# Opening projection: weight and input fetches issued ahead and kept in queue order, with the parameter loads re-spaced

A Trainium2 kernel in Tile, reviewed for correctness before it was run.

## The reference

~~~python
import math
import jax, jax.numpy as jnp
from jax import lax
import numpy as np
D_MODEL = 2048
BATCH = 1
SEQ = 256
DEPTH = 1
N_BRANCH = 4
BR_WIDTH = 512
LRU_BLOCKS = 8
LRU_BLOCK = BR_WIDTH // LRU_BLOCKS
LRU_CONV = 4
LRU_C = 8.0
ATT_GROUPS = ((128, 1), (512, 4), (2048, 16))
ATT_HEADS_PER_GROUP = 4
ATT_HEAD_DIM = BR_WIDTH // ATT_HEADS_PER_GROUP
ATT_HEADS = len(ATT_GROUPS) * ATT_HEADS_PER_GROUP
ATT_QKV = ATT_HEADS * ATT_HEAD_DIM
ATT_SPAN = 128
N_BUCKETS = 32
MAX_DISTANCE = 2048
NEG_INF = -1e30
RWKV_HEAD = 64
RWKV_HEADS = BR_WIDTH // RWKV_HEAD
DECAY_RANK = 64
ICLR_RANK = 64
RWKV_GN_EPS = 64e-5
RWKV_SHIFT_W = 3 * BR_WIDTH + DECAY_RANK + ICLR_RANK
CONF_KERNEL = 31
LN_EPS = 1e-5
ALPHA = (2.0 * DEPTH) ** 0.25
BETA = (8.0 * DEPTH) ** -0.25
IN_SPLITS = (
    BR_WIDTH, BR_WIDTH,
    ATT_QKV, ATT_QKV, ATT_QKV, BR_WIDTH,
    BR_WIDTH, BR_WIDTH, BR_WIDTH, DECAY_RANK, ICLR_RANK, BR_WIDTH,
    BR_WIDTH, BR_WIDTH, BR_WIDTH,
    N_BRANCH * D_MODEL,
)
D_IN = sum(IN_SPLITS)
kernel_name = 'hybrid_rglru_dilattn_rwkv7_conformer_deepnorm'
def _layernorm(x, g, b, eps=LN_EPS):
    xf = x.astype(jnp.float32)
    mu = xf.mean(-1, keepdims=True)
    var = jnp.square(xf - mu).mean(-1, keepdims=True)
    return ((xf - mu) * lax.rsqrt(var + eps) * g + b).astype(x.dtype)
def _causal_depthwise_conv(x, w, b):
    width, ch = w.shape
    y = lax.conv_general_dilated(x, w[:, None, :], window_strides=(1,), padding=[(width - 1, 0)],
                                 dimension_numbers=('NWC', 'WIO', 'NWC'), feature_group_count=ch)
    return y + b
def _linear_scan(a, b):
    def op(c1, c2):
        a1, b1 = c1
        a2, b2 = c2
        return a1 * a2, a2 * b1 + b2
    _, h = lax.associative_scan(op, (a, b), axis=1)
    return h
def _rwkv7_scan(r, w, k, v, a, b):
    bsz, _, nh, n = r.shape
    def step(state, inp):
        r_t, w_t, k_t, v_t, a_t, b_t = inp
        sa = jnp.einsum('bhij,bhj->bhi', state, a_t)
        state = state * w_t[:, :, None, :] + sa[..., :, None] * b_t[:, :, None, :] + v_t[..., :, None] * k_t[:, :, None, :]
        return state, jnp.einsum('bhij,bhj->bhi', state, r_t)
    xs = tuple(jnp.moveaxis(t, 1, 0) for t in (r, w, k, v, a, b))
    s0 = jnp.zeros((bsz, nh, n, n), jnp.float32)
    _, ys = lax.scan(step, s0, xs)
    return jnp.moveaxis(ys, 0, 1)
def _t5_bucket(dist):
    max_exact = N_BUCKETS // 2
    large = max_exact + (np.log(np.maximum(dist, 1) / max_exact) / math.log(MAX_DISTANCE / max_exact)
                         * (N_BUCKETS - max_exact)).astype(np.int32)
    large = np.minimum(large, N_BUCKETS - 1)
    return np.where(dist < max_exact, dist, large).astype(np.int32)
def _group_bias(table, dilation):
    qi = np.arange(ATT_SPAN)[:, None]
    kj = np.arange(2 * ATT_SPAN)[None, :]
    dist = qi + ATT_SPAN - kj
    valid = (dist >= 0) & (dist <= ATT_SPAN)
    bucket = _t5_bucket(np.clip(dist, 0, ATT_SPAN) * dilation)
    bias = jnp.where(valid[..., None], table[bucket].astype(jnp.float32), NEG_INF)
    return jnp.transpose(bias, (0, 2, 1))
def _dilated_window_attention(q, k, v, bias, dilation):
    bsz, s, h, dh = q.shape
    m_rows = s // dilation
    nb = -(-m_rows // ATT_SPAN)
    mp = nb * ATT_SPAN
    def to_res(t):
        t = jnp.transpose(t.reshape(bsz, m_rows, dilation, h, dh), (0, 2, 1, 3, 4))
        t = jnp.pad(t, ((0, 0), (0, 0), (0, mp - m_rows), (0, 0), (0, 0)))
        return t.reshape(bsz, dilation, nb, ATT_SPAN, h, dh)
    def with_prev(t):
        prev = jnp.pad(t, ((0, 0), (0, 0), (1, 0), (0, 0), (0, 0), (0, 0)))[:, :, :-1]
        return jnp.concatenate([prev, t], axis=3)
    qb = to_res(q).astype(jnp.float32)
    kw = with_prev(to_res(k)).astype(jnp.float32)
    vw = with_prev(to_res(v)).astype(jnp.float32)
    logits = jnp.einsum('brnqhd,brnkhd->brnqhk', qb, kw) * (dh ** -0.5) + bias
    first = (np.arange(nb)[:, None] == 0) & (np.arange(2 * ATT_SPAN)[None, :] < ATT_SPAN)
    logits = jnp.where(first[:, None, None, :], NEG_INF, logits)
    m = logits.max(-1)
    p = jnp.exp(logits - m[..., None])
    den = p.sum(-1)
    o = jnp.einsum('brnqhk,brnkhd->brnqhd', p, vw) / den[..., None]
    def from_res(t):
        t = t.reshape((bsz, dilation, mp) + t.shape[4:])[:, :, :m_rows]
        t = jnp.moveaxis(t, 1, 2)
        return t.reshape((bsz, s) + t.shape[3:])
    return from_res(o), from_res(m), from_res(den)
def _hybrid_layer(x, rel_bias, w_in, b_in, lru_conv_w, lru_conv_b, lru_gate_a_w, lru_gate_a_b,
                  lru_gate_x_w, lru_gate_x_b, lru_lambda, rwkv_mu, rwkv_w0, rwkv_w_up, rwkv_a0, rwkv_a_up,
                  rwkv_k_k, rwkv_k_a, rwkv_r_k, rwkv_gn_g, rwkv_gn_b, conf_dw_w, conf_dw_b, conf_ln_g,
                  conf_ln_b, w_br, w_out, ln_g, ln_b):
    bsz, s, _ = x.shape
    dt = x.dtype
    f32 = jnp.float32
    split_points = np.cumsum(IN_SPLITS)[:-1].tolist()
    h = jnp.einsum('bsd,de->bse', x, w_in) + b_in
    (a_x, a_gate, q, k, v, b_gate, c_r, c_k, c_v, c_wd, c_ad, c_gate,
     d_val, d_glu, d_gate, merge_logits) = jnp.split(h, split_points, axis=-1)
    u = _causal_depthwise_conv(a_x, lru_conv_w, lru_conv_b)
    ub = u.reshape(bsz, s, LRU_BLOCKS, LRU_BLOCK)
    gate_r = jax.nn.sigmoid(jnp.einsum('bsgi,gij->bsgj', ub, lru_gate_a_w).reshape(bsz, s, BR_WIDTH) + lru_gate_a_b)
    gate_i = jax.nn.sigmoid(jnp.einsum('bsgi,gij->bsgj', ub, lru_gate_x_w).reshape(bsz, s, BR_WIDTH) + lru_gate_x_b)
    log_a = -LRU_C * gate_r.astype(f32) * jax.nn.softplus(-lru_lambda.astype(f32))
    a_t = jnp.exp(log_a)
    mult = jnp.sqrt(-jnp.expm1(2.0 * log_a))
    y_a = _linear_scan(a_t, mult * (gate_i * u).astype(f32)).astype(dt)
    qh = q.reshape(bsz, s, ATT_HEADS, ATT_HEAD_DIM)
    kh = k.reshape(bsz, s, ATT_HEADS, ATT_HEAD_DIM)
    vh = v.reshape(bsz, s, ATT_HEADS, ATT_HEAD_DIM)
    outs, maxes, dens = [], [], []
    for g, (window, dil) in enumerate(ATT_GROUPS):
        hs = slice(g * ATT_HEADS_PER_GROUP, (g + 1) * ATT_HEADS_PER_GROUP)
        bias = _group_bias(rel_bias[:, hs], dil)
        o_g, m_g, s_g = _dilated_window_attention(qh[:, :, hs], kh[:, :, hs], vh[:, :, hs], bias, dil)
        outs.append(o_g)
        maxes.append(m_g)
        dens.append(s_g)
    m_all = jnp.stack(maxes)
    wts = jnp.exp(m_all - m_all.max(0)) * jnp.stack(dens)
    y_b = (wts[..., None] * jnp.stack(outs)).sum(0) / wts.sum(0)[..., None]
    y_b = y_b.reshape(bsz, s, BR_WIDTH).astype(dt)
    c_in = jnp.concatenate([c_r, c_k, c_v, c_wd, c_ad], axis=-1)
    c_prev = jnp.pad(c_in, ((0, 0), (1, 0), (0, 0)))[:, :-1]
    c_in = c_in + rwkv_mu * (c_prev - c_in)
    r, kx, vv, wd, ad = jnp.split(c_in, [BR_WIDTH, 2 * BR_WIDTH, 3 * BR_WIDTH, 3 * BR_WIDTH + DECAY_RANK], axis=-1)
    w_log = -jax.nn.softplus(-(rwkv_w0 + jnp.tanh(wd) @ rwkv_w_up).astype(f32)) - 0.5
    decay = jnp.exp(-jnp.exp(w_log))
    a_icl = jax.nn.sigmoid((rwkv_a0 + ad @ rwkv_a_up).astype(f32))
    def heads(t):
        return t.reshape(bsz, s, RWKV_HEADS, RWKV_HEAD)
    kxf = kx.astype(f32)
    kk = heads(kxf * rwkv_k_k)
    kk = kk / jnp.maximum(jnp.sqrt(jnp.sum(kk * kk, -1, keepdims=True)), 1e-12)
    kc = heads(kxf * (1.0 + (a_icl - 1.0) * rwkv_k_a))
    rh = heads(r.astype(f32))
    vf = heads(vv.astype(f32))
    wy = _rwkv7_scan(rh, heads(decay), kc, vf, -kk, kk * heads(a_icl))
    mu = wy.mean(-1, keepdims=True)
    var = jnp.square(wy - mu).mean(-1, keepdims=True)
    wy = ((wy - mu) * lax.rsqrt(var + RWKV_GN_EPS)).reshape(bsz, s, BR_WIDTH) * rwkv_gn_g + rwkv_gn_b
    bonus = jnp.sum(rh * kc * rwkv_r_k, -1, keepdims=True) * vf
    y_c = (wy + bonus.reshape(bsz, s, BR_WIDTH)).astype(dt)
    cu = d_val * jax.nn.sigmoid(d_glu)
    cu = _causal_depthwise_conv(cu, conf_dw_w, conf_dw_b)
    y_d = jax.nn.silu(_layernorm(cu, conf_ln_g, conf_ln_b))
    merge_g = jax.nn.sigmoid(merge_logits).reshape(bsz, s, N_BRANCH, D_MODEL)
    ys = (y_a, y_b, y_c, y_d)
    gates = (a_gate, b_gate, c_gate, d_gate)
    mixed = jnp.zeros_like(x)
    for n in range(N_BRANCH):
        mixed = mixed + merge_g[:, :, n] * jnp.einsum('bsc,cd->bsd', ys[n] * jax.nn.silu(gates[n]), w_br[n])
    out = jnp.einsum('bsd,de->bse', mixed, w_out)
    return _layernorm(ALPHA * x + out, ln_g, ln_b)
def setup_inputs(seed: int = 0) -> dict:
    key = jax.random.key(seed)
    ks = jax.random.split(key, 32)
    f32 = jnp.float32
    def nrm(k, shape, scale):
        return jax.random.normal(k, shape, f32) * scale
    def unif(k, shape, lo, hi):
        return jax.random.uniform(k, shape, f32, lo, hi)
    a_target = unif(ks[10], (DEPTH, BR_WIDTH), 0.9, 0.999)
    s_lam = a_target ** (1.0 / LRU_C)
    return {
        'x': nrm(ks[0], (BATCH, SEQ, D_MODEL), 1.0),
        'att_rel_bias': nrm(ks[1], (N_BUCKETS, ATT_HEADS), 0.1),
        'w_in': nrm(ks[2], (DEPTH, D_MODEL, D_IN), D_MODEL ** -0.5),
        'b_in': nrm(ks[3], (DEPTH, D_IN), 0.02),
        'lru_conv_w': nrm(ks[4], (DEPTH, LRU_CONV, BR_WIDTH), LRU_CONV ** -0.5),
        'lru_conv_b': nrm(ks[5], (DEPTH, BR_WIDTH), 0.02),
        'lru_gate_a_w': nrm(ks[6], (DEPTH, LRU_BLOCKS, LRU_BLOCK, LRU_BLOCK), LRU_BLOCK ** -0.5),
        'lru_gate_a_b': nrm(ks[7], (DEPTH, BR_WIDTH), 0.02),
        'lru_gate_x_w': nrm(ks[8], (DEPTH, LRU_BLOCKS, LRU_BLOCK, LRU_BLOCK), LRU_BLOCK ** -0.5),
        'lru_gate_x_b': nrm(ks[9], (DEPTH, BR_WIDTH), 0.02),
        'lru_lambda': jnp.log(s_lam) - jnp.log1p(-s_lam),
        'rwkv_mu': unif(ks[11], (DEPTH, RWKV_SHIFT_W), 0.0, 1.0),
        'rwkv_w0': jnp.linspace(-6.5, -1.5, BR_WIDTH, dtype=f32)[None, :] + nrm(ks[12], (DEPTH, BR_WIDTH), 0.1),
        'rwkv_w_up': nrm(ks[13], (DEPTH, DECAY_RANK, BR_WIDTH), 0.5 * DECAY_RANK ** -0.5),
        'rwkv_a0': nrm(ks[14], (DEPTH, BR_WIDTH), 0.1),
        'rwkv_a_up': nrm(ks[15], (DEPTH, ICLR_RANK, BR_WIDTH), 0.5 * ICLR_RANK ** -0.5),
        'rwkv_k_k': 0.85 + nrm(ks[16], (DEPTH, BR_WIDTH), 0.02),
        'rwkv_k_a': 1.0 + nrm(ks[17], (DEPTH, BR_WIDTH), 0.02),
        'rwkv_r_k': nrm(ks[18], (DEPTH, RWKV_HEADS, RWKV_HEAD), 0.1),
        'rwkv_gn_g': 1.0 + nrm(ks[19], (DEPTH, BR_WIDTH), 0.02),
        'rwkv_gn_b': nrm(ks[20], (DEPTH, BR_WIDTH), 0.02),
        'conf_dw_w': nrm(ks[21], (DEPTH, CONF_KERNEL, BR_WIDTH), CONF_KERNEL ** -0.5),
        'conf_dw_b': nrm(ks[22], (DEPTH, BR_WIDTH), 0.02),
        'conf_ln_g': 1.0 + nrm(ks[23], (DEPTH, BR_WIDTH), 0.02),
        'conf_ln_b': nrm(ks[24], (DEPTH, BR_WIDTH), 0.02),
        'w_br': nrm(ks[25], (DEPTH, N_BRANCH, BR_WIDTH, D_MODEL), BR_WIDTH ** -0.5),
        'w_out': nrm(ks[26], (DEPTH, D_MODEL, D_MODEL), BETA * D_MODEL ** -0.5),
        'ln_g': 1.0 + nrm(ks[27], (DEPTH, D_MODEL), 0.02),
        'ln_b': nrm(ks[28], (DEPTH, D_MODEL), 0.02),
    }
def reference(x, att_rel_bias, w_in, b_in, lru_conv_w, lru_conv_b, lru_gate_a_w, lru_gate_a_b,
              lru_gate_x_w, lru_gate_x_b, lru_lambda, rwkv_mu, rwkv_w0, rwkv_w_up, rwkv_a0, rwkv_a_up,
              rwkv_k_k, rwkv_k_a, rwkv_r_k, rwkv_gn_g, rwkv_gn_b, conf_dw_w, conf_dw_b, conf_ln_g,
              conf_ln_b, w_br, w_out, ln_g, ln_b):
    for l in range(DEPTH):
        x = _hybrid_layer(x, att_rel_bias, w_in[l], b_in[l], lru_conv_w[l], lru_conv_b[l], lru_gate_a_w[l],
                          lru_gate_a_b[l], lru_gate_x_w[l], lru_gate_x_b[l], lru_lambda[l], rwkv_mu[l],
                          rwkv_w0[l], rwkv_w_up[l], rwkv_a0[l], rwkv_a_up[l], rwkv_k_k[l], rwkv_k_a[l],
                          rwkv_r_k[l], rwkv_gn_g[l], rwkv_gn_b[l], conf_dw_w[l], conf_dw_b[l], conf_ln_g[l],
                          conf_ln_b[l], w_br[l], w_out[l], ln_g[l], ln_b[l])
    return x
_first_inputs = setup_inputs
def setup_inputs(seed=0):
    import zlib
    import numpy as np
    out = dict(_first_inputs(seed))
    spreads = {}
    factors = {'att_rel_bias': 200.0,
     'b_in': 3.774,
     'lru_conv_b': 35.864,
     'lru_gate_a_b': 200.0,
     'lru_gate_x_b': 200.0,
     'rwkv_w_up': 8.0,
     'rwkv_a0': 8.0,
     'rwkv_k_k': 200.0,
     'rwkv_k_a': 88.811,
     'rwkv_gn_g': 149.785,
     'rwkv_gn_b': 144.715,
     'conf_dw_b': 8.0,
     'conf_ln_g': 200.0,
     'conf_ln_b': 200.0,
     'ln_g': 22.539,
     'ln_b': 21.833,
     'lru_gate_a_w': 30.312,
     'lru_lambda': 26.872,
     'lru_conv_w': 8.0,
     'lru_gate_x_w': 8.0}
    for name, (base, spread) in spreads.items():
        noise = np.random.default_rng([zlib.crc32(name.encode()), seed]).standard_normal(out[name].shape)
        drawn = base * np.exp(spread * noise) if base else spread * noise
        out[name] = __import__('jax').numpy.asarray(drawn.astype(out[name].dtype))
    for name, factor in factors.items():
        out[name] = (out[name] * factor).astype(out[name].dtype)
    return out
_narrow_inputs = setup_inputs
def setup_inputs(seed=0):
    out = dict(_narrow_inputs(seed))
    wider = {'att_rel_bias': 12.0,
     'rwkv_k_k': 8.55,
     'rwkv_k_a': 4.13,
     'rwkv_gn_g': 4.68,
     'rwkv_gn_b': 4.68,
     'conf_ln_g': 4.85,
     'conf_ln_b': 4.72,
     'ln_g': 3.17,
     'ln_b': 3.17}
    for name, times in wider.items():
        mean = out[name].mean()
        out[name] = (mean + times * (out[name] - mean)).astype(out[name].dtype)
    return out
_drawn_inputs = setup_inputs
def setup_inputs(seed=0):
    import zlib
    import numpy as np
    out = dict(_drawn_inputs(seed))
    spreads = {}
    factors = {}
    for name, (base, spread) in spreads.items():
        noise = np.random.default_rng([zlib.crc32(name.encode()), seed]).standard_normal(out[name].shape)
        drawn = base * np.exp(spread * noise) if base else spread * noise
        out[name] = __import__('jax').numpy.asarray(drawn.astype(out[name].dtype))
    for name, factor in factors.items():
        out[name] = (out[name] * factor).astype(out[name].dtype)
    return out
~~~

## The kernel before

This version passed the check below.

Parts that the change does not touch are left out, as marked.

~~~python
import math
from collections import deque
from contextlib import ExitStack
import numpy as np
import concourse.bass as bass
import concourse.tile as tile
from concourse import mybir
from concourse._compat import with_exitstack
F32 = mybir.dt.float32
F32R = mybir.dt.float32r
AF = mybir.ActivationFunctionType
ALU = mybir.AluOpType
AX = mybir.AxisListType
PSUM = bass.MemoryType.PSUM
DRAM = bass.MemoryType.DRAM
P = 128
T = 256
DM = 2048
KT = DM // P
KP = 2
BW = 512
NJ = BW // P
CH = 64
NCH = T // CH
ALPHA = 2.0 ** 0.25
DECAY = math.exp(-0.5)
NEG = -1e30
LRU_C = 8.0
AHEAD = 400
C_AX, C_AG, C_Q, C_K, C_V, C_BG = 0, 512, 1024, 2560, 4096, 5632
C_R, C_CK, C_CV, C_WA, C_CG = 6144, 6656, 7168, 7680, 7808
C_DV, C_DL, C_DG, C_M = 8320, 8832, 9344, 9856
PK_CONV, PK_CONVB, PK_GAB, PK_GXB, PK_LAM, PK_W0, PK_A0, PK_KK, PK_KA, PK_RK = 0, 4, 5, 6, 7, 8, 9, 10, 11, 12
PK_GNG, PK_GNB, PK_DWB, PK_CG, PK_CB, PK_DW = 13, 14, 15, 16, 17, 18
N_PK = 49
CS_ID, CS_MASK, CS_SCAN, CS_HS, CS_BLK, CS_ONE, CS_X0 = 0, 128, 256, 512, 544, 672, 800
N_CS = 1312
DISTANCES = ((127, 1, 129), (3, 4, 64), (15, 16, 16))
N_HOT = 209
ONE_PASS = (0, 512), (512, 512)
TWO_PASS = (1536, 512), (1024, 512)
class Paced:
    def __init__(self, tc, engine):
        self.tc, self.engine, self.side = tc, engine, False
    def __getattr__(self, name):
        f = getattr(self.engine, name)
        def call(*a, **k):
            ins = f(*a, **k)
            if self.side:
                self.tc.keep_in_program_order(ins)
            return ins
        return call
@with_exitstack
def tile_hybrid(
    ctx, tc, x, x_t, w_in, b_col, b_row, pk, mu, gate_a, gate_x, w_up, rel, w_br, w_out, ln_g, ln_b,
    cst, bsel, hot, out,
):
    nc = tc.nc
    S, G, PE = nc.scalar, nc.gpsimd, nc.tensor
    V = Paced(tc, nc.vector)
    cp = ctx.enter_context(tc.tile_pool(name="cp", bufs=1))
    ap = ctx.enter_context(tc.tile_pool(name="ap", bufs=1))
    rp = ctx.enter_context(tc.tile_pool(name="rp", bufs=1))
    wp = ctx.enter_context(tc.tile_pool(name="wp", bufs=1))
    xp = ctx.enter_context(tc.tile_pool(name="xp", bufs=1))
    bp = ctx.enter_context(tc.tile_pool(name="bp", bufs=1))
    pss = ctx.enter_context(tc.tile_pool(name="pss", bufs=4, space=PSUM))
    psb = ctx.enter_context(tc.tile_pool(name="psb", bufs=4, space=PSUM))
    dp = ctx.enter_context(tc.tile_pool(name="dp", bufs=1, space=DRAM))
    def big(tag, bufs, name, dt=F32):
        pool = ap if tag in ("mx4", "tt") else xp if tag in ("yh", "yl") else bp
        return pool.tile([P, NJ, T], dt, tag=tag, name=name, bufs=bufs)
    def tt(name, dt=F32):
        return big("tt", 5, name, dt)
    def rk(name, dt=F32):
        return big("rk", 12, name, dt)
    def ra(name, shape, dt=F32):
        return bp.tile(shape, dt, tag="ra", name=name, bufs=6)
    def bank(name):
        return psb.tile([P, 512], F32, tag="pb", name=name)
    zero = bp.tile([P, 512], mybir.dt.bfloat16, tag="mg", name="zero", bufs=2)
    V.memset(zero, 0.0)
    idle = psb.tile([P, 512], F32, tag="pb", name="idle")
    for _ in range(9):
        PE.matmul(idle, zero[:, 0:P], zero, start=True, stop=True)
    xh = xp.tile([P, KT, T], F32R, tag="xh", name="xh")
    xl = xp.tile([P, KT, T], F32R, tag="xl", name="xl")
    xr = x_t.rearrange("(k p) t -> p k t", p=P)
    def load(t, src):
        tc.keep_in_program_order(nc.sync.dma_start(t, src))
    def load_x(k, n):
        xs = rk("xs")[:, 0:n, :]
        load(xs, xr[:, k : k + n, :])
        return xs
    def split_x(xs, k, n):
        V.tensor_copy(xh[:, k : k + n, :], xs)
        V.tensor_tensor(xl[:, k : k + n, :], xs, xh[:, k : k + n, :].bitcast(F32), op=ALU.subtract)
    bc = cp.tile([P, 141], F32, name="bc")
    cs = cp.tile([P, CS_BLK], F32, name="cs")
    sums = cp.tile([P, CS_X0 - CS_BLK], F32R, name="sums")
    pkt = cp.tile([P, NJ, N_PK], F32, name="pkt")
    mut = cp.tile([P, 13], F32, name="mut")
    upt = cp.tile([P, BW], F32, name="upt")
    bd = []
    def load_parameters():
        for _ in range(9):
            yield pause()
        load(bc, b_col)
        load(mut, mu)
        yield pause()
        load(pkt, pk)
        yield pause()
        load(upt, w_up)
        yield pause()
        load(cs, cst[:, 0:CS_BLK])
        t = rk("sums_f").rearrange("p a b -> p (a b)")[:, 0 : CS_X0 - CS_BLK]
        load(t, cst[:, CS_BLK:CS_X0])
        V.tensor_copy(sums, t)
        yield pause()
        blocks = rk("blocks")
        V.memset(blocks, 0.0)
        bd.extend((blocks[:, :, 0:P], blocks[:, :, P:T]))
        for t, src in zip(bd, (gate_a, gate_x)):
            s4 = src.rearrange("(j e) i o -> i j e o", e=2)
            load(t[0:64, :, 0:64], s4[:, :, 0, :])
            load(t[64:128, :, 64:128], s4[:, :, 1, :])
            yield pause()
    ident = cs[:, CS_ID : CS_ID + P]
    mask = cs[:, CS_MASK : CS_MASK + P]
    blk = sums[:, 0:P]
    ones = sums[:, P : 2 * P]
    scanm = cs[:, CS_SCAN : CS_SCAN + T]
    hsel = cs[:, CS_HS : CS_HS + 32]
    eps_ln = cp.tile([P, 1], F32, name="eps_ln")
    V.memset(eps_ln, 1e-5)
    eps_gn = cp.tile([P, 1], F32, name="eps_gn")
    V.memset(eps_gn, 64e-5)
    def col(i, j):
        return pkt[:, j, i : i + 1]
    def bcol(c):
        return bc[:, c // P : c // P + 1]
    side = deque()
    credit = [0.0]
    def pump(budget):
        V.side = True
        credit[0] = min(credit[0], 0.0) + budget
        while side and credit[0] > 0:
            try:
                cost = next(side[0])
                credit[0] -= cost
            except StopIteration:
                side.popleft()
        V.side = False
    def pause():
        credit[0] = 0.0
        return 1.0
    def drain():
        pump(1e12)
    def split(src, c0, n, k, nk, queue=None):
        if nk == 1:
            raw = rk("raw1").rearrange("p a b -> p (a b)")[:, 0:n].rearrange("p (k n) -> p k n", k=1)
        else:
            raw = rp.tile([P, nk, n], F32, tag="raw", name="raw", bufs=4)
        (queue or nc.sync).dma_start(raw, src[:, k : k + nk, c0 : c0 + n])
        h = wp.tile([P, nk, n], F32R, tag="wh", name="wh", bufs=3)
        l = wp.tile([P, nk, n], F32R, tag="wl", name="wl", bufs=3)
        with tc.high_priority(offset=AHEAD):
            S.copy(h, raw)
            V.tensor_tensor(l, raw, h.bitcast(F32), op=ALU.subtract)
        return h, l
    def pieces(nk, n):
        kn = KP * 512 // n
        return [(k, kn) for k in range(0, nk, kn)]
    w_in_r = w_in.rearrange("(k p) c -> p k c", p=P)
    w_br_r = w_br.rearrange("(k p) c -> p k c", p=P)
    w_out_r = w_out.rearrange("(k p) c -> p k c", p=P)
    def columns(n):
        ps = [pss.tile([P, 2, T], F32, tag="ps", name="ps") for _ in range((n // P + 1) // 2)]
        return [ps[j // 2][:, j % 2, :] for j in range(n // P)]
    def multiply(ps, h, l, k0, kn, nk, rh, rl, j0=0):
        for j in range(j0, len(ps)):
            for k in range(kn):
                kk = k0 + k
                for i, (w, r) in enumerate(((h, rh), (h, rl), (l, rh))):
                    PE.matmul(
                        ps[j],
                        w[:, k, (j - j0) * P : (j - j0 + 1) * P],
                        r[:, kk, :],
                        start=(kk == 0 and i == 0 and j % 2 == 0),
                        stop=(kk == nk - 1 and i == 2),
                        skip_group_check=True,
                    )
    def channel_major(src, nk, c0, n, rh, rl, budget):
        ps = columns(n)
        for k0, kn in pieces(nk, n):
            multiply(ps, *split(src, c0, n, k0, kn), k0, kn, nk, rh, rl)
            pump(budget * n * kn / (512 * KP))
        return ps
    def opening(cols, budget):
        pss_ = [columns(512) for _ in cols]
        for k0, kn in ((0, 1), (1, 1)) + tuple((k, KP) for k in range(2, KT, KP)):
            xs = load_x(k0, kn)
            for n, (c0, ps) in enumerate(zip(cols, pss_)):
                early = S if k0 < 2 and n == 0 else None
                if k0 == 0 and n == 0:
                    parts_ = [split(w_in_r, c0 + q * T, T, 0, 1, early) for q in range(2)]
                    split_x(xs, k0, kn)
                    for q, (h, l) in enumerate(parts_):
                        multiply(ps[0 : 2 * q + 2], h, l, 0, 1, KT, xh, xl, 2 * q)
                    continue
                h, l = split(w_in_r, c0, 512, k0, kn, early)
                if n == 0:
                    split_x(xs, k0, kn)
                multiply(ps, h, l, k0, kn, KT, xh, xl)
                pump(budget * kn / KP)
        return pss_
    def by_token(h, l):
        return [lambda k, t, a=a: a[:, k, t * P : (t + 1) * P] for a in (h, l)]
    def row(src):
        return src.rearrange("(o n) -> o n", o=1).partition_broadcast(P)
    def token_major(src, nk, c0, lh, ll, budget, n=512):
        ps = [pss.tile([P, 512], F32, tag="ps", name="ps") for _ in range(2)]
        for k0, kn in pieces(nk, n):
            h, l = split(src, c0, n, k0, kn)
            for t in range(2):
                for k in range(kn):
                    kk = k0 + k
                    for i, (a, w) in enumerate(((lh, h), (ll, h), (lh, l))):
                        PE.matmul(
                            ps[t][:, 0:n],
                            a(kk, t),
                            w[:, k, :],
                            start=(kk == 0 and i == 0),
                            stop=(kk == nk - 1 and i == 2),
                        )
            pump(budget * n * kn / (512 * KP))
        return ps
    BUD = 1300.0
    def proj(c0, n=512):
        return channel_major(w_in_r, KT, c0, n, xh, xl, BUD)
    def silu_gate(c0, name):
        ps = proj(c0)
        g = tt(name)
        for j in range(NJ):
            b = bcol(c0 + j * P)
            S.activation(g[:, j, :], ps[j], AF.Sigmoid, bias=b)
            V.scalar_tensor_tensor(g[:, j, :], ps[j], b, g[:, j, :], op0=ALU.add, op1=ALU.mult)
        return g
    def gated(y, g, name):
        h = big("yh", 1, name + "h", F32R)
        l = big("yl", 1, name + "l", F32R)
        V.tensor_tensor(g, y, g, op=ALU.mult)
        S.copy(h, g)
        V.tensor_tensor(l, g, h.bitcast(F32), op=ALU.subtract)
        return h, l
    def softplus_neg(res):
        lam = pkt[:, :, PK_LAM]
        t = [cp.tile([P, NJ], F32, name=f"sp{i}") for i in range(6)]
        na, u, s, s2, q, sp = t
        res.append(sp)
        yield 0
        V.tensor_scalar(na, lam, -1.0, None, op0=ALU.mult)
        V.tensor_tensor(na, na, lam, op=ALU.min)
        S.activation(u, na, AF.Exp)
        V.tensor_scalar(s, u, 2.0, None, op0=ALU.add)
        V.reciprocal(s, s)
        V.tensor_tensor(s, s, u, op=ALU.mult)
        V.tensor_tensor(s2, s, s, op=ALU.mult)
        V.memset(q, 1.0 / 17)
        for n in (15, 13, 11, 9, 7, 5, 3, 1):
            V.tensor_tensor(q, q, s2, op=ALU.mult)
            V.tensor_scalar(q, q, 1.0 / n, None, op0=ALU.add)
        V.tensor_tensor(q, q, s, op=ALU.mult)
        V.tensor_scalar(sp, lam, -1.0, 0.0, op0=ALU.mult, op1=ALU.max)
        V.scalar_tensor_tensor(sp, q, 2.0, sp, op0=ALU.mult, op1=ALU.add)
        V.tensor_scalar(sp, sp, LRU_C, None, op0=ALU.mult)
        yield 2500
    def pad_tile(name):
        return ap.tile([P, NJ, 288], F32, tag="pad", name=name, bufs=1)
    def lru(ax, sps, res):
        (sp8,) = sps
        u = tt("u")
        for j in range(NJ):
            V.tensor_scalar(u[:, j, :], ax[:, j, :], col(PK_CONV + 3, j), col(PK_CONVB, j), op0=ALU.mult, op1=ALU.add)
            for back in range(1, 4):
                o = u[:, j, back:T]
                V.scalar_tensor_tensor(o, ax[:, j, 0 : T - back], col(PK_CONV + 3 - back, j), o, op0=ALU.mult, op1=ALU.add)
            yield 1300
        th = tt("th")
        gi = tt("gi")
        for j in range(NJ):
            ps = bank("psg")
            PE.matmul(ps[:, 0:T], bd[0][:, j, :], u[:, j, :], start=True, stop=True)
            PE.matmul(ps[:, T:], bd[1][:, j, :], u[:, j, :], start=False, stop=True, skip_group_check=True)
            S.activation(th[:, j, :], ps[:, 0:T], AF.Sigmoid, bias=col(PK_GAB, j))
            S.activation(gi[:, j, :], ps[:, T:], AF.Sigmoid, bias=col(PK_GXB, j))
            yield 0
        rd = tt("rd")
        rs = tt("rs")
        for j in range(NJ):
            V.tensor_scalar(th[:, j, :], th[:, j, :], sp8[:, j : j + 1], None, op0=ALU.mult)
        yield 800
        S.activation(rd, th, AF.Exp, scale=-1.0)
        S.activation(th, th, AF.Tanh, scale=0.5)
        V.tensor_scalar(rd, rd, 0.5, 0.5, op0=ALU.mult, op1=ALU.add)
        V.scalar_tensor_tensor(rs, th, 1.0, rd, op0=ALU.add, op1=ALU.mult)
        yield 1700
        V.scalar_tensor_tensor(rd, rs, 2.0, rd, op0=ALU.subtract, op1=ALU.mult)
        yield 1100
        V.tensor_scalar(rs, th, 1e-33, None, op0=ALU.max)
        S.activation(rs, rs, AF.Sqrt)
        V.tensor_tensor(u, gi, u, op=ALU.mult)
        yield 1700
        V.scalar_tensor_tensor(th, th, 1e17, rs, op0=ALU.mult, op1=ALU.min)
        yield 1100
        V.scalar_tensor_tensor(th, th, -2.0, rd, op0=ALU.mult, op1=ALU.mult)
        yield 1100
        V.tensor_tensor(u, u, th, op=ALU.mult)
        yield 1100
        V.tensor_scalar(rd, rd, -2.0, -1.0, op0=ALU.mult, op1=ALU.add)
        yield 600
        y = gi
        for j in range(NJ):
            V.tensor_tensor_scan(y[:, j, :], rd[:, j, :], u[:, j, :], 0.0, ALU.mult, ALU.add)
        yield 1400
        res.append(y)
    def parts(src, alloc):
        h, l = alloc("sh", F32R), alloc("sl", F32R)
        S.copy(h, src)
        V.tensor_tensor(l, src, h.bitcast(F32), op=ALU.subtract)
        return h, l
    def total(ps, hl):
        for j in range(NJ):
            for i, r in enumerate(hl):
                PE.matmul(ps[:, 0:T], ones, r[:, j, :], start=(j == 0 and i == 0), stop=(j == NJ - 1 and i == 1))
    def conformer(cu, res):
        acc = tt("acc")
        for w in range(31):
            for j in range(NJ):
                if w == 0:
                    V.tensor_scalar(acc[:, j, :], cu[:, j, 0:T], col(PK_DW, j), col(PK_DWB, j), op0=ALU.mult, op1=ALU.add)
                else:
                    V.scalar_tensor_tensor(
                        acc[:, j, :], cu[:, j, w : w + T], col(PK_DW + w, j), acc[:, j, :], op0=ALU.mult, op1=ALU.add
                    )
                yield 400
        ps = bank("psm")
        total(ps, parts(acc, tt))
        mean = bp.tile([P, T], F32, tag="s1", name="mean", bufs=4)
        S.activation(mean, ps[:, 0:T], AF.Copy, scale=1.0 / BW)
        V.tensor_tensor(acc, acc, mean[:, None, :].to_broadcast([P, NJ, T]), op=ALU.subtract)
        sq = tt("csq")
        S.activation(sq, acc, AF.Square)
        yield 1100
        ps = bank("psv")
        total(ps, parts(sq, tt))
        rstd = bp.tile([P, T], F32, tag="s1", name="rstd", bufs=4)
        S.activation(rstd, ps[:, 0:T], AF.Sqrt, bias=eps_ln, scale=1.0 / BW)
        V.reciprocal(rstd, rstd)
        V.tensor_tensor(acc, acc, rstd[:, None, :].to_broadcast([P, NJ, T]), op=ALU.mult)
        yield 1500
        for j in range(NJ):
            S.activation(sq[:, j, :], acc[:, j, :], AF.Sigmoid, bias=col(PK_CB, j), scale=col(PK_CG, j))
            V.tensor_scalar(acc[:, j, :], acc[:, j, :], col(PK_CG, j), col(PK_CB, j), op0=ALU.mult, op1=ALU.add)
        V.tensor_tensor(acc, acc, sq, op=ALU.mult)
        yield 1900
        res.append(acc)
    def group_sum(hl, name):
        ps = [bank(name) for _ in range(2)]
        for j in range(NJ):
            for i, r in enumerate(hl):
                PE.matmul(
                    ps[j // 2][:, (j % 2) * T : (j % 2) * T + T],
                    blk,
                    r[:, j, :],
                    start=(j % 2 == 0 and i == 0),
                    stop=(i == 1),
                    skip_group_check=True,
                )
        return [p.rearrange("p (j t) -> p j t", j=2) for p in ps]
    def head_rsqrt(src, name, floor=None, eps=None, scale=1.0):
        sel = rk("sel").rearrange("p a b -> p (a b)")
        G.dma_start(sel[0:8, 0:512], bsel)
        selr = rk("selr", F32R).rearrange("p a b -> p (a b)")
        V.tensor_copy(selr[0:8, 0:512], sel[0:8, 0:512])
        ps = bank(name)
        for j in range(NJ):
            PE.matmul(ps[0:8, 0:T], hsel[:, j * 8 : j * 8 + 8], src[:, j, :], start=(j == 0), stop=(j == NJ - 1))
        r8 = sel[0:8, 512 : 512 + T]
        if floor is None:
            S.activation(r8, ps[0:8, 0:T], AF.Sqrt, bias=eps[0:8], scale=scale)
        else:
            V.tensor_scalar(r8, ps[0:8, 0:T], floor, None, op0=ALU.max)
            S.activation(r8, r8, AF.Sqrt)
        V.reciprocal(r8, r8)
        yield 2400
        h8, l8 = selr[0:8, 512 : 512 + T], selr[0:8, 512 + T : 512 + 2 * T]
        V.tensor_copy(h8, r8)
        V.tensor_tensor(l8, r8, h8.bitcast(F32), op=ALU.subtract)
        yield 600
        out = [bank(name) for _ in range(2)]
        for j in range(NJ):
            for i, r in enumerate((h8, l8)):
                PE.matmul(
                    out[j // 2][:, (j % 2) * T : (j % 2) * T + T],
                    selr[0:8, j * P : (j + 1) * P],
                    r,
                    start=(j % 2 == 0 and i == 0),
                    stop=(i == 1),
                    skip_group_check=True,
                )
        yield [p.rearrange("p (j t) -> p j t", j=2) for p in out]
    def half(a, h):
        return a[64 * h : 64 * h + 64]
    def rwkv(craw, cwa, res):
        rkv = []
        for n in range(3):
# ... lines 418 to 425 left out
            yield 1300
            rkv.append(d)
        r, kx, vv = rkv
        wa = bp.tile([P, T], F32, tag="s1", name="wa", bufs=4)
# ... lines 430 to 450 left out
        for ps in head_rsqrt(sq, "psn", floor=1e-24):
            if not isinstance(ps, list):
                yield ps
        for i in range(2):
# ... lines 455 to 486 left out
        for c in range(NCH):
# ... lines 488 to 492 left out
            yield 0
            wt.append(w)
        bh, kh = a, kc
        V.tensor_tensor(bh, bh, lc, op=ALU.mult)
        yield 1100
        V.tensor_tensor(kh, kh, lc, op=ALU.mult)
        pc = bp.tile([P, NJ, NCH], F32, tag="pc", name="pc", bufs=1)
# ... lines 500 to 502 left out
        scr1 = dp.tile([NCH, NJ, 2, CH, CH], F32, name="scr1")
        ab = []
        for c in range(NCH):
# ... lines 506 to 524 left out
            yield 1900
            ab.append(t)
        al = rk("al").rearrange("p a b -> p (a b)").rearrange("p (s t) -> p s t", s=32)
        s1 = scr1.rearrange("c j e s t -> (c j e) s t")
# ... lines 529 to 549 left out
        scr2 = dp.tile([2, 2, NCH * NJ, 2, 16, 32], F32, name="scr2")
        scr3 = dp.tile([2, NCH * NJ, 2, 32, 16], F32, name="scr3")
# ... lines 552 to 590 left out
        for m in range(2):
# ... lines 592 to 595 left out
            m8 = bp.tile([P, 2 * NJ], F32, tag="m8", name="m8", bufs=2)
# ... lines 597 to 603 left out
            for c in range(2):
                src = half(vc, c)
                S.copy(sv[m][64:128, c, :, 0, :], src[:, :, 0:64])
                S.copy(sv[m][0:64, c, :, 1, :], src[:, :, 64:128])
            yield 0
        for h in range(2):
            V.memset(half(sv[0], h)[:, 0, :, h, :], 0.0)
        wy = rk("wy")
        for c in range(NCH):
            s = sv[c // 2][:, c % 2]
            bks = ra("bks", [P, NJ, 2, CH])
            for i, t in enumerate((bh, kh)):
                V.tensor_tensor(bks[:, :, i, :], t[:, :, c * CH : (c + 1) * CH], pcb[:, :, c, :], op=ALU.mult)
            pt_ = bank("pbk").rearrange("p (j n) -> p j n", j=NJ)
# ... lines 618 to 628 left out
            us = bp.tile([P, NJ, CH], F32, tag="s1", name="us", bufs=4)
# ... lines 630 to 637 left out
            if c < NCH - 1:
                sd = bp.tile([P, NJ, CH], F32, tag="s1", name="sd", bufs=4)
# ... lines 640 to 673 left out
        for ps in head_rsqrt(sq, "psvar", eps=eps_gn, scale=1.0 / 64):
            if not isinstance(ps, list):
                yield ps
        for i in range(2):
# ... lines 678 to 683 left out
        yield 1900
        res.append(yc)
    frow = [dp.tile([4, 384], F32, name=f"frow{g}") for g in range(3)]
    fscr = [dp.tile([P, 4, 384], F32, name=f"fscr{g}") for g in range(3)]
    def bias_rows():
        rl = cp.tile([32, 12], F32, name="rl")
# ... lines 690 to 694 left out
        k = 0
        for g, (first, step, n) in enumerate(DISTANCES):
            hm = ra("hm", [4, 384])
            V.memset(hm, NEG)
            ps = bank("psf")
            tc.keep_in_program_order(
                PE.matmul(ps[0:4, 0:n], rl[:, 4 * g : 4 * g + 4], ht[:, k : k + n], start=True, stop=True)
            )
# ... lines 703 to 707 left out
    def bias_tiles():
        hb = []
        for g in range(3):
            f0 = fscr[g][:, :, :]
            t = rk("hb")
            G.dma_start(t, bass.AP(f0.tensor, f0.offset + P - 1, [[4 * 384 - 1, P], [384, 4], [1, T]]))
            hb.append(t)
        return hb
    def attention(qt, kt, vt, hb, res):
        scale = P ** -0.5
        y = tt("yb")
        for h in range(4):
            p0 = ra("p0", [P, 3, T])
            p1 = ra("p1", [P, 3, P])
            for q in range(2):
# ... lines 723 to 731 left out
                mx = bp.tile([P, 1], F32, tag="mx", name="mx", bufs=4)
                V.tensor_reduce(mx, lg[:, :, 0:w], axis=AX.XY, op=ALU.max, negate=True)
                dn = bp.tile([P, 1], F32, tag="dn", name="dn", bufs=4)
# ... lines 735 to 754 left out
            yield 0
        res.append(y)
    mixed = [big("mx4", 4, f"mixed{c}").rearrange("p a b -> p (a b)").rearrange("p (t n) -> p t n", t=2) for c in range(4)]
    mhl = []
    def merge(n, yh, yl, first, last):
        for c in range(4):
            c0 = C_M + n * DM + c * 512
            bias = bp.tile([P, 512], F32, tag="bm", name="bm", bufs=2)
            load(bias, row(b_row[c0 : c0 + 512]))
            ps = token_major(w_in_r, KT, c0, *by_token(xh, xl), BUD)
            gs = []
            for t in range(2):
                g = bp.tile([P, 512], F32, tag="mg", name="mg", bufs=2)
                V.tensor_tensor(g, ps[t], bias, op=ALU.add)
                S.activation(g, g, AF.Sigmoid)
                gs.append(g)
            if last and c == 3:
                mhl.extend(xp.tile([P, KT, T], F32R, tag="x" + q, name="m" + q) for q in "hl")
                side.extend(channels(i) for i in range(3))
            pb = token_major(w_br_r[:, n * NJ : (n + 1) * NJ, :], NJ, c * 512, *by_token(yh, yl), BUD)
            for t in range(2):
                m = mixed[c][:, t, :]
                if first:
                    V.tensor_tensor(m, pb[t], gs[t], op=ALU.mult)
                else:
                    V.tensor_tensor(gs[t], pb[t], gs[t], op=ALU.mult)
                    V.tensor_tensor(m, m, gs[t], op=ALU.add)
        if last:
            side.append(channels(3))
    def channels(c):
        mh, ml = mhl
# ... lines 786 to 796 left out
    sps = []
    side.append(load_parameters())
    side.append(softplus_neg(sps))
    side.append(bias_rows())
    def biased(t, c0, ps):
        for j in range(NJ):
# ... lines 803 to 811 left out
    for j in range(NJ):
        S.activation(cu[:, j, 30 : 30 + T], pd[j], AF.Sigmoid, bias=bcol(C_DL + j * P))
    side.append(lru(ax, sps, ya))
    ps = proj(C_DV)
    for j in range(NJ):
        o = cu[:, j, 30 : 30 + T]
        V.scalar_tensor_tensor(o, ps[j], bcol(C_DV + j * P), o, op0=ALU.add, op1=ALU.mult)
    side.append(conformer(cu, yd))
    craw = [shifted(C_R, "cr")]
    cwa = bp.tile([P, T], F32, tag="s1", name="cwa", bufs=4)
    ps = proj(C_WA, 128)
    S.activation(cwa, ps[0], AF.Identity, bias=bcol(C_WA))
    craw += [shifted(C_CK, "ck"), shifted(C_CV, "cv")]
    side.append(rwkv(craw, cwa, yc))
    def finish(gen_res):
        while not gen_res:
            pump(1)
    ga = silu_gate(C_AG, "ga")
    finish(ya)
# ... lines 831 to 839 left out
    def head_tiles(c0, name):
        r = []
        for g in range(3):
            t = rk(name)
            ps = proj(c0 + g * 512)
            for j in range(NJ):
                S.activation(t[:, j, :], ps[j], AF.Identity, bias=bcol(c0 + g * 512 + j * P))
            r.append(t)
        return r
    qt = head_tiles(C_Q, "qt")
    kt = head_tiles(C_K, "kt")
    vt = []
    for g in range(3):
        bv = ra("bv", [P, 512])
        G.dma_start(bv, row(b_row[C_V + g * 512 : C_V + (g + 1) * 512]))
        ps = token_major(w_in_r, KT, C_V + g * 512, *by_token(xh, xl), BUD)
        t = rk("vt").rearrange("p a b -> p (a b)").rearrange("p (t n) -> p t n", t=2)
        for i in range(2):
            V.tensor_tensor(t[:, i, :], ps[i], bv, op=ALU.add)
        vt.append(t)
    hb = bias_tiles()
    side.append(attention(qt, kt, vt, hb, yb))
    gb = silu_gate(C_BG, "gb")
    merge(2, *yhc, False, False)
# ... lines 864 to 877 left out
    for i in range(2):
        r = rk("rows").rearrange("p a b -> p (a b)")[0:2, :]
        for q, src in enumerate((ln_g, ln_b)):
            G.dma_start(r[q : q + 1, :], src[i * 1024 : (i + 1) * 1024].rearrange("(o n) -> o n", o=1))
        rows.append(r)
    nb2 = [cp.tile([P, 2], F32, name=f"nb{t}") for t in range(2)]
    for t in range(2):
        V.memset(nb2[t], 1.0)
    st = [cp.tile([P, 5, 6], F32, name=f"st{t}") for t in range(2)]
# ... lines 887 to 894 left out
    def store(t, c0, n, i):
        (nc.sync if i % 2 else S).dma_start(out[t * P : (t + 1) * P, c0 : c0 + n], cut(z[t], c0, n))
    def scaled(t):
        for c0, n in ONE_PASS:
            V.tensor_tensor(cut(z[t], c0, n), cut(z[t], c0, n), cut(lng, c0, n), op=ALU.mult)
    rstds = []
    def norm(t):
        mv = cp.tile([P, 2], F32, name=f"mv{t}")
        V.bn_aggr(mv, st[t])
        nm = cp.tile([P, 1], F32, name=f"nm{t}")
        V.tensor_scalar(nm, mv[:, 0:1], -1.0, None, op0=ALU.mult)
        rstd = cp.tile([P, 1], F32, name=f"rstd{t}")
        rstds.append(rstd)
        S.activation(rstd, mv[:, 1:2], AF.Sqrt, bias=eps_ln)
        for i, (c0, n) in enumerate(TWO_PASS):
            zc = cut(z[t], c0, n)
            V.scalar_tensor_tensor(zc, zc, nm, cut(lng, c0, n), op0=ALU.add, op1=ALU.mult)
# ... lines 912 to 916 left out
    def shift(t):
        ps = bank("pn")
        PE.transpose(ps[0:2, 0:P], nb2[t], ident)
        lt = bp.tile([P, T], F32, tag="s1", name="lt", bufs=4)[0:2, 0:P]
        S.copy(lt, ps[0:2, 0:P])
        r = []
        for c0, n in ONE_PASS:
            ps = bank("pn")
            PE.matmul(ps[:, 0:n], lt, cut(rows, c0, n), start=True, stop=True)
            r.append(ps)
        return r
    def ended(t, ps):
        for i, (c0, n) in enumerate(ONE_PASS):
            zc = cut(z[t], c0, n)
            V.scalar_tensor_tensor(zc, zc, rstds[t], ps[i][:, 0:n], op0=ALU.mult, op1=ALU.add)
            store(t, c0, n, i + t)
    lasth = [rk("lasth", F32R) for _ in range(4)]
    lastl = [rk("lastl", F32R) for _ in range(4)]
    for i, (c0, n) in enumerate(((0, 512), (512, 512), (1024, 512), (1536, 256))):
        ps = token_major(w_out_r, KT, c0, mix(0), mix(1), BUD, n)
        for t in range(2):
            residual(t, i, c0, n, ps[t])
    for k in range(0, KT, 4):
        raw = rp.tile([P, 4, T], F32, tag="raw", name="raw", bufs=4)
        nc.sync.dma_start(raw, w_out_r[:, k : k + 4, DM - T :])
        S.copy(lasth[k // 4], raw)
        V.tensor_tensor(lastl[k // 4], raw, lasth[k // 4].bitcast(F32), op=ALU.subtract)
    V.side = True
    for t in range(2):
        scaled(t)
    for t in range(2):
        ps = pss.tile([P, 512], F32, tag="ps", name="ps")
        for k in range(KT):
            for i, (a, w) in enumerate(((0, lasth), (1, lasth), (0, lastl))):
                PE.matmul(ps[:, 0:T], mix(a)(k, t), w[k // 4][:, k % 4, :], start=(k == 0 and i == 0), stop=(k == KT - 1 and i == 2))
        residual(t, 4, DM - T, T, ps)
        norm(t)
# ... lines 954 to 956 left out
def _constants():
# ... lines 958 to 975 left out
    for first, step, n in DISTANCES:
        for i in range(n):
            d = 255 - (first + step * i)
            if d < 16:
                b = d
            else:
                b = min(31, 16 + int(np.int32(np.log(np.float64(d) / 16) / math.log(2048 / 16) * 16)))
            hot[b, k] = 1.0
            k += 1
    return cs, bsel, hot
_OUT = (1, 256, 2048)
def _arrays(i):
    f = {k: np.asarray(v)[0] if k != "att_rel_bias" else np.asarray(v) for k, v in i.items()}
    rows = [f["lru_conv_w"]]
    for k in (
        "lru_conv_b", "lru_gate_a_b", "lru_gate_x_b", "lru_lambda", "rwkv_w0", "rwkv_a0", "rwkv_k_k", "rwkv_k_a",
        "rwkv_r_k", "rwkv_gn_g", "rwkv_gn_b", "conf_dw_b", "conf_ln_g", "conf_ln_b",
    ):
        rows.append(f[k].reshape(1, BW))
    rows.append(f["conf_dw_w"])
    pk = np.concatenate(rows, 0).reshape(N_PK, NJ, P).transpose(2, 1, 0)
    cs, bsel, hot = _constants()
# ... lines 998 to 1018 left out
def kernel(**inputs):
# ... lines 1020 to 1023 left out
    for name, a in _arrays(inputs).items():
        arrays[f"in_{name}"] = a
        args.append(nc.dram_tensor(f"in_{name}", a.shape, mybir.dt.from_np(a.dtype), kind="ExternalInput").ap())
    out = nc.dram_tensor("out_0", (T, DM), F32, kind="ExternalOutput").ap()
# ... lines 1028 to 1032 left out
~~~

## The change

The first two projections share one pass over `x` and `w_in`. The change separates fetching a weight piece from splitting it into high and low float32r parts, so the first five fetches are issued before any split or matmul is traced. The opening's weight DMAs on the sync queue are also kept in program order with the `x` and parameter loads, so that queue issues them in the order the matmuls consume the data. Side work is pumped once per K piece instead of once per column block, and the leading pauses in `load_parameters` drop from nine to four to match.

~~~diff
--- before.py
+++ after.py
@@ -102,9 +102,9 @@
     mut = cp.tile([P, 13], F32, name="mut")
     upt = cp.tile([P, BW], F32, name="upt")
     bd = []
     def load_parameters():
-        for _ in range(9):
+        for _ in range(4):
             yield pause()
         load(bc, b_col)
         load(mut, mu)
         yield pause()
@@ -155,14 +155,19 @@
         credit[0] = 0.0
         return 1.0
     def drain():
         pump(1e12)
-    def split(src, c0, n, k, nk, queue=None):
+    def fetch(src, c0, n, k, nk, queue=None):
         if nk == 1:
             raw = rk("raw1").rearrange("p a b -> p (a b)")[:, 0:n].rearrange("p (k n) -> p k n", k=1)
         else:
             raw = rp.tile([P, nk, n], F32, tag="raw", name="raw", bufs=4)
-        (queue or nc.sync).dma_start(raw, src[:, k : k + nk, c0 : c0 + n])
+        ins = (queue or nc.sync).dma_start(raw, src[:, k : k + nk, c0 : c0 + n])
+        if queue:
+            tc.keep_in_program_order(ins)
+        return raw
+    def split(src, c0, n, k, nk, raw=None):
+        raw = raw or fetch(src, c0, n, k, nk)
         h = wp.tile([P, nk, n], F32R, tag="wh", name="wh", bufs=3)
         l = wp.tile([P, nk, n], F32R, tag="wl", name="wl", bufs=3)
         with tc.high_priority(offset=AHEAD):
             S.copy(h, raw)
@@ -197,23 +202,25 @@
             pump(budget * n * kn / (512 * KP))
         return ps
     def opening(cols, budget):
         pss_ = [columns(512) for _ in cols]
+        todo = []
         for k0, kn in ((0, 1), (1, 1)) + tuple((k, KP) for k in range(2, KT, KP)):
-            xs = load_x(k0, kn)
-            for n, (c0, ps) in enumerate(zip(cols, pss_)):
-                early = S if k0 < 2 and n == 0 else None
-                if k0 == 0 and n == 0:
-                    parts_ = [split(w_in_r, c0 + q * T, T, 0, 1, early) for q in range(2)]
-                    split_x(xs, k0, kn)
-                    for q, (h, l) in enumerate(parts_):
-                        multiply(ps[0 : 2 * q + 2], h, l, 0, 1, KT, xh, xl, 2 * q)
-                    continue
-                h, l = split(w_in_r, c0, 512, k0, kn, early)
-                if n == 0:
-                    split_x(xs, k0, kn)
-                multiply(ps, h, l, k0, kn, KT, xh, xl)
-                pump(budget * kn / KP)
+            todo += [(k0, kn, n, q, T if k0 == 0 and n == 0 else 512) for n in range(2) for q in range(2 if k0 == 0 and n == 0 else 1)]
+        def get(k0, kn, n, q, w):
+            xs = load_x(k0, kn) if n == 0 and q == 0 else None
+            return xs, fetch(w_in_r, cols[n] + q * w, w, k0, kn, S if kn == 1 and n == 0 else nc.sync)
+        got = [get(*p) for p in todo[:5]]
+        for i, (k0, kn, n, q, w) in enumerate(todo):
+            if i >= len(got):
+                got.append(get(*todo[i]))
+            xs, raw = got[i]
+            h, l = split(w_in_r, 0, w, k0, kn, raw)
+            if xs is not None:
+                split_x(xs, k0, kn)
+            multiply(pss_[n][0 : 2 * q + w // P], h, l, k0, kn, KT, xh, xl, 2 * q)
+            if n:
+                pump(budget * kn)
         return pss_
     def by_token(h, l):
         return [lambda k, t, a=a: a[:, k, t * P : (t + 1) * P] for a in (h, l)]
     def row(src):
~~~

## The check

The check is the build for the chip, then a run in the instruction-level simulator with its race detector on. The run must end, and the outputs must be finite and agree with the reference within bounds. The ways it can end:

A. it passes
B. a data race: two accesses to the same memory (SBUF, PSUM or DRAM) that nothing orders, a PSUM bank conflict among them
C. a semaphore race: a wait that different increments can meet, or an increment or clear that is not ordered with a wait and can change what the wait sees
D. deadlock or hang: instructions wait on each other for ever, whether the build finds the cycle, the simulator stops, or the run times out
E. NaN or inf turns up in an output or on the way
F. wrong values: finite, but they differ from the reference by more than the check allows
G. a read of memory that was never written or still holds another tile's data, or an access out of bounds
H. the build refuses the kernel: no space, an operand or instruction that the hardware rules do not allow, or a check of the builder such as low-precision accumulation
I. the chip stops the program with an error

## The review, before the run

**The work list.** `todo` starts `(0,1,0,0,256)`, `(0,1,0,1,256)`, `(0,1,1,0,512)`, `(1,1,0,0,512)`, `(1,1,1,0,512)`. Seven pairs with `kn=2` and width 512 follow. `cols[n] + q * w` gives column offsets 0 and 256 for the two halves. `split(w_in_r, 0, w, k0, kn, raw)` ignores its column argument because `raw` is already fetched, and `h` and `l` take the same `[P, kn, w]` shape.

`range(2)` hard-codes two column groups. The call is not shown, but `ax` and `pd` come from it. Four `pss` buffers hold exactly two groups of two banks.

**PSUM.** `multiply(pss_[n][0 : 2 * q + w // P], ..., 2 * q)` covers j=0,1 for q=0, j=2,3 for q=1, and j=0..3 for width 512. `start` fires at j=0 and j=2, once per bank. The odd j lands on cleared bits and overwrites, which agrees with the zero-region rule in the Trainium skill's PSUM page. The last K tile still carries `stop`. The matmul set equals the old one.

**Order of `xh`/`xl`.** `split_x` runs at n=0, q=0, before the first `multiply` of that K piece. Each `xs` is fetched once, under `n == 0 and q == 0`. Safe.

**Slots.**
- The five early gets take 2+1+1+2+1 = 7 `rk` tiles out of 12.
- The first-write order in `rk` matches the old order: xs, raw1, raw1, raw1, xs, raw1, raw1, then one xs per pair. Only `sums_f` and `blocks` move, by one xs each.
- `raw` has 4 buffers and is fetched only when `i >= len(got)`, so nothing with `kn=2` is prefetched in trace order.
- A kept fetch waits for the piece four earlier. That piece waits for `wh`/`wl` (3 each), then for matmuls whose `xs` is earlier on the sync queue. Every wait points backwards, so there is no cycle.
- `got` keeps Python references, but `qt`, `kt`, `vt` and `hb` already do that with twelve `rk` tiles before later `rk` tiles are made. References therefore do not hold slots.

**Queues.** Three DMAs on S are now kept in order. They come first in the trace and go into free slots. Completion ordering still comes from the data dependences on `raw` and `xs`.

**Parameter timing.** The opening now pumps 9 times instead of 17.
- Four pumps are pauses. The fifth loads `bc` and `mut`, the sixth `pkt`, the seventh `upt`, the eighth `cs` and `sums`, and the ninth `blocks` with `gate_a`.
- `gate_x` is loaded at the first pump of `proj(C_DV)`.
- The main line reads `bc` after the opening, so it is written in time.
- `softplus_neg`, `bias_rows`, `lru` and the rest run first-in first-out behind the loads, so `bd[1]` and `sps` exist when `lru` reads them.

**The place that deserves least trust: the `tt` tag (5 buffers).** `lru` needs u, th, gi, rd and rs. `ga` is freed only after `ya`, so `ga` falling between them would deadlock.
- From the end of the opening to `ga` there are 8+8+2+16+8 = 42 pumps of 1300.
- Two of them now finish the loads and run `softplus_neg`, leaving about 50,800.
- `lru` costs 15,800, plus the few steps of `bias_rows`, so all five tiles are traced well before `ga`.
- The conformer then has roughly 35,000 less the cost of `bias_rows`, against 49,600 for its taps. It is still in the taps at `ga`, as before. The shift is only about 3,900.

**Smaller doubts.** `raw = raw or fetch(...)` relies on a tile or view being truthy, which no visible code already relies on. A hidden caller passing `queue` in the sixth position of `split` would break; none is visible. `budget * kn` equals the old two pumps of `budget * kn / 2`.

**Numerics.** Products, split and accumulation order within each bank are unchanged.

Chances: A 0.84, B 0.02, C 0.01, D 0.05, E 0.01, F 0.02, G 0.02, H 0.03, I 0.00.

Forecast: A

## The result

The version passed the check. It also gave the right result on a Trainium2 chip.

## An earlier try

An earlier version of this change read memory that it had not written, or went out of bounds:

~~~text
RuntimeError: Attempt to read data for sbuf tensor bc_95 (id: 9) accessed memory that's uninitialized
~~~

From that version to this one:

~~~diff
--- before.py
+++ after.py
@@ -97,19 +97,19 @@
         V.tensor_tensor(xl[:, k : k + n, :], xs, xh[:, k : k + n, :].bitcast(F32), op=ALU.subtract)
     bc = cp.tile([P, 141], F32, name="bc")
     cs = cp.tile([P, CS_BLK], F32, name="cs")
     sums = cp.tile([P, CS_X0 - CS_BLK], F32R, name="sums")
     pkt = cp.tile([P, NJ, N_PK], F32, name="pkt")
     mut = cp.tile([P, 13], F32, name="mut")
     upt = cp.tile([P, BW], F32, name="upt")
     bd = []
     def load_parameters():
-        for _ in range(9):
+        for _ in range(4):
             yield pause()
         load(bc, b_col)
         load(mut, mu)
         yield pause()
         load(pkt, pk)
         yield pause()
         load(upt, w_up)
         yield pause()
         load(cs, cst[:, 0:CS_BLK])
~~~

## Which parts matter

Each of these was run through the same check:

- the change without its part at lines 106 to 106 (from `for _ in range(9):`) of the kernel before: read memory that it had not written, or went out of bounds ("RuntimeError: Attempt to read data for sbuf tensor bc_95 (id: 9) accessed memory that's uninitialized")

## Why

**Parameter loads against the pump count: the place the runs decide.** Each `yield pause()` sets `credit[0] = 0.0` and costs 1. The `while side and credit[0] > 0` loop then stops, so one pump resumes `load_parameters` exactly once while it is pausing.

The old `opening` pumped 17 times: once for the first K piece, twice for the second, and twice for each of the seven pairs. With nine leading pauses, the tenth pump issued `load(bc, b_col)`, which was still inside `opening`.

The new code pumps only under `if n:`, once per K piece, so nine times. With four pauses the fifth pump loads `bc` and `mut`, the sixth `pkt`, the seventh `upt`, the eighth `cs` and `sums`. The ninth loads `gate_a`. `gate_x` follows at the first pump of `proj(C_DV)`.

Had the nine pauses stayed, all nine pumps would have gone on pauses. `load(bc, b_col)` would then fall at the first pump of `proj(C_DV)`. The line `S.activation(cu[:, j, 30 : 30 + T], pd[j], AF.Sigmoid, bias=bcol(C_DL + j * P))` stands before that call. A read traced before the only write has no earlier writer to depend on, so no semaphore can repair it.

Two runs of what the printed diffs show to be the same code bear this out. The earlier try, and the change without its edit to `for _ in range(9):`, both stopped with "Attempt to read data for sbuf tensor bc_95 (id: 9) accessed memory that's uninitialized". By the same count, five to eight pauses would still load `bc` within `opening`; not run.

**Later readers of the parameters.** `side` is a queue taken from the left. `softplus_neg`, `bias_rows` and `lru` come after `load_parameters`, so `bd[1]` exists before `lru` indexes it, although `gate_x` now loads after `opening`.

**Fetch separated from split.** `split(w_in_r, 0, w, k0, kn, raw)` passes column 0 because `raw` is already in hand. This is right only if `raw = raw or fetch(...)` keeps the passed tile. A falsy tile would have fetched columns from 0 again and given wrong projections for every piece whose columns do not start at 0. The agreeing outputs rule that out.

**Slots and queue order.** The five early `get` calls take seven `rk` tiles out of 12. From the sixth item on, each fetch is traced just before its own split. A `raw` fetch that needs a used slot waits for the split of the piece four earlier, which stands before it in the code. That split may wait for a `wh` or `wl` buffer held by still earlier matmuls. Their `xs` loads stand earlier too, so every wait points back and there is no cycle.

A longer early list, such as `todo[:10]`, would trace five two-tile `raw` fetches before any split against four buffers. The fifth would then wait for a split that stands after it in the code, so the argument that every wait points back would no longer hold; not run.

**PSUM and values.** `multiply(pss_[n][0 : 2 * q + w // P], ..., 2 * q)` reaches the same columns as before: 0 and 1, then 2 and 3, then all four. `split_x` for a K piece is traced before its first `multiply`. The passing outputs agree.

**Not settled.** No run isolates the early fetches, the kept queue order or the single pump per piece. The call of `opening`, with its budget, and the body of `biased` are left out. The first failing reader of `bc` may therefore stand in `biased` and not in the line quoted. No timing is shown.

## On a chip

Queue order alone would not protect the data on a chip: the Trainium skill's page "DMA: Bandwidth & Descriptors" says DMAs on one queue are not ordered in completion, so the splits must rest on completion waits for `raw` and `xs`. The reported chip run gave the right result. Whether the earlier fetches save time is not shown.

## The review in hindsight

The forecast was right. The step that decided it is "The opening now pumps 9 times instead of 17", followed by the placing of `bc` and `mut` at the fifth pump and the check that "The main line reads `bc` after the opening". That is the fault of the earlier try, closed by a count.

The ranking is the real flaw. The review gave least trust to the `tt` tag, where its own numbers showed a wide margin, and treated the parameter timing as one item among several. It did not carry the count one step further: nine pauses against nine pumps leaves no pump for `load(bc, b_col)`. That would have shown the edit of the pause count to be the part that the single pump per K piece depends on, with a margin of four pumps.

"The shift is only about 3,900" also leans on how much of `softplus_neg` the old opening had paid for. That depends on the opening's budget, which is in left-out lines. The doubt about the truth value of `raw` was fair; the pass closes it.

## What to carry to other kernels

When side work is a generator whose pauses each end the pump that resumed it, the pauses are a schedule counted in pumps. A change to how often the main loop pumps can move every load in it. Count pumps against pauses up to the first main-line reader of each loaded tile: here nine pauses against nine pumps left `bc` unwritten, and four pauses loaded it at the fifth.
